# Two-layer transformer trunk with two attention kinds and RMS normalisation

A Trainium2 kernel in raw Bass, and a series of changes to it. Each change is traced through the code, then its result is given.

Each engine runs its own instruction stream, and all but set-up and the final output sit in a `Fori(0, DEPTH)` loop over the two layers. The sync engine streams weight tiles, the residual and the strips by DMA. The scalar engine makes the high parts of weights and activations, the softmax and the tanh gates; the vector and pool engines make the low parts, so each projection product is three matmuls into PSUM. Units of four slots (attention with a relative bias) or two slots (attention with rope and sinks) overlap the projections of one head pair with the attention of the pair before. Explicit semaphores such as `w_lo_done`, `proj_free`, `rows_done` and `y_hi_done` order all engines.

## The inputs

The reference program's inputs, by name, type and shape:

~~~text
x: float32 [1, 512, 2048]
norm_g: float32 [2, 2048]
w_in: float32 [2, 2048, 6400]
a_rel_bias: float32 [2, 16, 257]
b_sinks: float32 [2, 16]
w_out: float32 [2, 2048, 2048]
final_norm_g: float32 [2048]
~~~

## The kernel

This version passes the check below. Parts that the changes do not touch are left out, as marked.

~~~python
from contextlib import ExitStack
import numpy as np
import concourse.bass as bass
from concourse import mybir
F32 = mybir.dt.float32
F32R = mybir.dt.float32r
ALU = mybir.AluOpType
ACT = mybir.ActivationFunctionType
P = 128
SEQ = 512
D_MODEL = 2048
DEPTH = 2
HEAD_DIM = 64
CHUNK = 64
A_WIDTH = 1024
B_WIDTH = 1024
KV_WIDTH = 128
REL = 257
EPS = 1e-6
ROPE_THETA = 10000.0
SCALE = HEAD_DIM ** -0.5
NEG = -1e30
LOWEST = 3.0e38
KT = D_MODEL // P
QT = SEQ // P
PAIRS = A_WIDTH // P
PTS = 4
KC = KT // PTS
A_SLOTS = 4 * PAIRS
IN_TILES = (4 * A_WIDTH + 2 * B_WIDTH + 2 * KV_WIDTH) // P
OUT_TILES = D_MODEL // P
TILES = IN_TILES + OUT_TILES
W_PAD = 2
E_A = 8
E_B = 4
E_LAYER = PAIRS * (E_A + E_B)
V_LAYER = PAIRS + 1
ROPES = PAIRS + 1
ROWS_LAYER = 2 * (PAIRS - 1) * (PTS - 1)
PV_A = (6, 11)
PV_B = (5, 7)
TURN_A = tuple(range(2, 2 + E_A))
TURN_B = (2, 3, 5, 6)
N_SET = 7
X_TILES = (2, 2, 4, 4, 4)
X_FIRST = tuple(sum(X_TILES[:c]) for c in range(len(X_TILES)))
OUT_KS = (range(0, 3), range(3, 7), range(7, 10), range(10, KT - 1))
POOL_OUT = [2, 5, 8, 11, 14]
VECTOR_OUT = [k for k in range(KT) if k not in POOL_OUT]
EXT = 640
PT_STEP = 384
PT_B = 896
PT_COLS = 2 * PT_B
N_CONST = 5
def trunk(nc, xT, w, rb, sinks, gains, cos, sin, eye, flip, ext, xs, out):
    with ExitStack() as ctx:
        def sb(name, shape, dt=F32):
            return ctx.enter_context(nc.sbuf_tensor(name, shape, dt))
        def bank(name):
            return ctx.enter_context(nc.psum_tensor(name, [P, SEQ], F32))
        def sem(name):
            return ctx.enter_context(nc.semaphore(name))
# ... lines 63 to 85 left out
        gain_sb = sb("gain_sb", [P, (DEPTH + 1) * KT])
        nsink = sb("nsink", [P, DEPTH * 2 * PAIRS])
        psink = sb("psink", [P, DEPTH * 2 * PAIRS])
        psink_now = sb("psink_now", [P, 2])
        nsink_now = sb("nsink_now", [P, 2])
        eps_sb = sb("eps_sb", [P, 1])
        scrap = sb("scrap", [P, 2])
        nmax = sb("nmax", [P, 2, 2])
        psum_e = sb("psum_e", [P, 2, 2])
        sink_e = sb("sink_e", [P, 2, 2])
        denom = sb("denom", [P, 2, 2])
        rden = sb("rden", [P, 2, 2])
        t_q, t_k, t_sw, t_ot, t_gate, t_graw, t_cos = (temp[:, i, :] for i in range(7))
# ... lines 99 to 109 left out
        const_in = sem("const_in")
        gains_in = sem("gains_in")
        const_set = sem("const_set")
        rb_in = sem("rb_in")
        ext_made = sem("ext_made")
        ext_out = sem("ext_out")
        x_in = [sem(f"x_in{c}") for c in range(len(X_TILES))]
        w_in = [sem("w_in0"), sem("w_in1")]
        w_first = [sem(f"w_first{c}") for c in range(PTS - 1)] + [w_in[0]]
        x_ready = sem("x_ready")
        x_stored = sem("x_stored")
        h_hi_done = sem("h_hi_done")
        h_lo_done = sem("h_lo_done")
# ... lines 123 to 177 left out
        def tile0(L):
            return L * TILES
        def pair_a(L, a):
            return L * (2 * PAIRS) + a
        def pair_b(L, b):
            return L * (2 * PAIRS) + b + PAIRS
        def step_a(L, a):
            return L * E_LAYER + a * E_A
        def step_b(L, b):
            return L * E_LAYER + b * E_B + PAIRS * E_A
        def chunk(c):
            return slice(c * KC * P, (c + 1) * KC * P)
        def att_a(L, a):
            return "a", pair_a(L, a), L * V_LAYER + a, step_a(L, a), 0
        def att_b(L, b, kv):
            return "b", pair_b(L, b), L * V_LAYER + PAIRS, step_b(L, b), kv
        def xy_tile(j):
            if isinstance(j, int):
                return xy[:, j, :]
            return xy[:, bass.ds(j, 1), :].rearrange("p o s -> p (o s)")
# ... lines 198 to 202 left out
                              ap=[list(first.ap[0]), [PT_STEP, i + 1], [1, P]])
                return dst, ps[:, 0:(i + 1) * P].rearrange("p (k c) -> p k c", c=P)
            first = e // 2 * PT_B
            if e % 2 == 0:
                return pt[:, first:first + 384], ps[:, 0:384]
            return pt[:, first + 384:first + PT_B], ps[:, :]
        def carry_wait(eng):
            eng.sem_inc(carried, 1)
        @block.sync
        def _(sp):
            def prefetch(T, s):
                sp.wait_ge(w_lo_done, T * PTS + (s + 1) * PTS)
                sp.dma_start(w_raw[:, s % 2, :], w_v[bass.ds(T * P + (s + 2) * P, P), :]).then_inc(w_in[s % 2], 16)
            def load_strips(L, a):
                pair = ext[bass.ds((L * PAIRS + a) * 2, 2), :]
                top = bass.AP(tensor=pair.tensor, offset=pair.offset, ap=[[1, 64], [EXT, 2], [1, SEQ]])
                end = bass.AP(tensor=pair.tensor, offset=pair.offset + 64, ap=[[1, 64], [EXT, 2], [1, SEQ - CHUNK]])
                sp.dma_start(strips[0:64, :, :], top).then_inc(strips_in, 16)
                sp.dma_start(strips[64:P, :, 0:SEQ - CHUNK], end).then_inc(strips_in, 16)
            def load_residual(L, j, par):
                sp.dma_start(res[par], xs[bass.ds(L * (KT * P) + j * P, P), :]).then_inc(res_in[par], 16)
            def store_x(L, j):
                with sp.If(L < DEPTH - 1):
                    sp.wait_ge(x_ready, L * KT + (j + (KT + 1)))
                    sp.dma_start(xs[bass.ds(L * (KT * P) + (j + KT) * P, P), :], xy_tile(j)).then_inc(x_stored, 16)
            sp.dma_start(w_raw[:, 0, chunk(0)], w[0][:, chunk(0)]).then_inc(w_first[0], 16)
            sp.dma_start(gain_sb[:, :], gains).then_inc(gains_in, 16)
            for c, (k, n) in enumerate(zip(X_FIRST, X_TILES)):
                sp.dma_start(xy[:, k:k + n, :], xT_v[:, k:k + n, :]).then_inc(x_in[c], 16)
                if c + 1 < PTS:
                    sp.dma_start(w_raw[:, 0, chunk(c + 1)], w[0][:, chunk(c + 1)]).then_inc(w_first[c + 1], 16)
            for c, n in enumerate(X_TILES):
                if c == len(X_TILES) - 1:
                    sp.dma_start(w_raw[:, 1, :], w[1]).then_inc(w_in[1], 16)
                sp.wait_ge(x_in[c], 16)
                sp.sem_inc(x_ready, n)
            sp.dma_start(ext_sb[:, EXT - REL:EXT], rb).then_inc(rb_in, 16)
            sink_rows = bass.AP(tensor=sinks.tensor, offset=sinks.offset, ap=[[0, P], [1, DEPTH * 2 * PAIRS]])
            sp.dma_start(psink[:, :], sink_rows).then_inc(const_in, 16)
            for dst, src in ((cos_sb, cos), (sin_sb, sin), (eye_sb, eye), (flip_sb, flip)):
                sp.dma_start(dst[:, :], src).then_inc(const_in, 16)
            with sp.Fori(0, DEPTH) as L:
                T = tile0(L)
                for s in range(2):
                    prefetch(T, s)
                with sp.If(L < 1):
                    sp.dma_start(xs[0:D_MODEL, :], xT).then_inc(x_stored, 16)
                for s in range(2, 4):
# ... lines 251 to 259 left out
                with sp.Fori(1, PAIRS) as u:
                    for s in range(2):
                        prefetch(T + (u * 2 + (A_SLOTS + 2)), s)
                sp.wait_ge(q_done, pair_b(L, PAIRS))
                sp.wait_ge(x_stored, L * (16 * OUT_TILES) + 16)
                for s in range(2):
# ... lines 266 to 268 left out
                with sp.Fori(1, OUT_TILES // 2) as o:
                    for s in range(2):
                        sp.wait_ge(x_ready, L * KT + (o * 2 + (s + KT - 1)))
                        load_residual(L, o * 2 + s, s)
                        store_x(L, o * 2 + (s - 2))
# ... lines 274 to 276 left out
            for k in range(KT):
                if k in POOL_OUT:
                    sp.wait_ge(out_made[1], POOL_OUT.index(k) + 1)
                else:
                    sp.wait_ge(out_made[0], VECTOR_OUT.index(k) + 1)
                sp.dma_start(out[k * P:(k + 1) * P, :], xy[:, k, :]).then_inc(out_stored, 16)
            sp.wait_ge(out_stored, 16 * KT)
            sp.wait_ge(x_stored, 16 + (DEPTH - 1) * 16 * OUT_TILES)
        @block.tensor
        def _(pe):
            def product(dst, n, k, start, stop):
                wh = w_hi[:, n % 2, k * P:(k + 1) * P]
                wl = w_lo[:, n % 2, k * P:(k + 1) * P]
                pe.matmul(dst, wh, act_hi[:, k, :], start=start, stop=False)
                pe.matmul(dst, wh, act_lo[:, k, :], start=False, stop=False)
                return pe.matmul(dst, wl, act_hi[:, k, :], start=False, stop=stop)
            def project(T, s, pt, ks=None, ready=None, ps=None, count=False):
                ps = ps_proj[s % 2] if ps is None else ps
                ks = range(pt * KC, (pt + 1) * KC) if ks is None else ks
                for k in ks:
                    if k % KC == 0 or k == ks[0]:
                        pe.wait_ge(w_lo_done, T * PTS + (s * PTS + k // KC + 1))
                    if ready is not None:
                        ready(k)
                    last = k == KT - 1
                    mm = product(ps[:, :], s, k, k == 0, last)
                    if last:
                        mm.then_inc(proj_done, 1)
                if count:
                    mm.then_inc(rows_done, 1)
            def wait_bank(T, s):
                pe.wait_ge(proj_free, T + (s - 1))
            def turn_v(v):
                pe.wait_ge(proj_free, v)
                for t in range(QT):
                    mm = pe.transpose(ps_o[0][:, t * P:(t + 1) * P], t_v[:, t * P:(t + 1) * P], eye_sb[:, :])
                mm.then_inc(v_turned, 1)
            def scores_a(g, v, e0, e):
                h, i = divmod(e, QT)
# ... lines 316 to 323 left out
                pe.matmul(dst, qs, k_hi2[:, h, 0:n], start=True, stop=False)
                pe.matmul(dst, qs, k_lo2[:, h, 0:n], start=False, stop=True).then_inc(s_done, 1)
            def turn_a(e0, e):
                i = e % QT
                pe.wait_ge(normed, e0 + (e + 1))
                if e >= 2:
                    pe.wait_ge(pt_done, e0 + (e - 1))
                for kt in range(i + 1):
                    mm = pe.transpose(ps_t[e % 2][:, kt * P:(kt + 1) * P], probs[:, e % 2, kt * P:(kt + 1) * P],
                                      flip_sb[:, :])
                mm.then_inc(turned, 1)
            def values_a(v, e0, h):
                if h == 0:
# ... lines 337 to 384 left out
            def attend(att, p):
                if att is None:
                    return
                kind, g, v, e0, kv = att
                if kind == "a":
                    if p in PV_A:
                        values_a(v, e0, PV_A.index(p))
                    if p in TURN_A:
                        turn_a(e0, TURN_A.index(p))
                    if p < E_A:
                        scores_a(g, v, e0, p)
                else:
                    if p in TURN_B:
                        turn_b(e0, TURN_B.index(p))
                    if p in PV_B:
                        values_b(v, e0, PV_B.index(p), kv)
                    if p < E_B:
                        scores_b(g, v, e0, p, kv)
            def unit(T, slots, att, last_is_v):
                for s in range(slots):
                    wait_bank(T, s)
                    for pt in range(PTS):
                        p = s * PTS + pt
                        attend(att, p)
                        if last_is_v and p == 1:
                            turn_v(T)
                        project(T, s, pt, count=slots == 2 and s == 1 and pt < PTS - 1)
            def mean_square(L):
                for src, ready, count in ((acc[1], acc_done[1], L * (KT // 2 - 1) + (KT // 2 - 1)),
# ... lines 414 to 416 left out
                    for t in range(QT):
                        mm = pe.matmul(ps_s[0][:, t:t + 1], src[:, t * P:(t + 1) * P], ones_sb[:, 0:1],
                                       start=src is acc[1] and t == 0, stop=src is sq[1] and t == QT - 1,
                                       skip_group_check=True)
                mm.then_inc(ms_done, 1)
            def spread(L, ps):
                pe.wait_ge(root_done, L + 1)
                for t in range(QT):
                    mm = pe.matmul(ps[:, t * P:(t + 1) * P], r_cols[:, t:t + 1].to_broadcast([P, P]), eye_sb[:, :],
                                   start=True, stop=True)
                mm.then_inc(spread_done, 1)
            pe.sem_inc(proj_done, 1)
            pe.sem_inc(rows_done, PTS - 1)
            pe.wait_ge(const_set, N_SET)
            with pe.Fori(0, DEPTH) as L:
                T = tile0(L)
                for s in range(4):
                    if s == 3:
                        wait_bank(T, s)
                    for pt in range(PTS):
                        if s == 2 and pt == 1:
                            spread(L, ps_s[1])
                        project(T, s, pt, ready=(lambda k: pe.wait_ge(h_lo_done, L * KT + (k + 1))) if s == 0 else None,
                                ps=ps_o[0] if s == 2 else None)
                    if s == 1:
# ... lines 442 to 450 left out
                    unit(T + (u * 2 + (A_SLOTS + 2)), 2, att_b(L, u - 1, 1), False)
                O = T + IN_TILES
                last_att = att_b(L, PAIRS - 1, 1)
                def y_ready(k):
                    pe.wait_ge(y_lo_done[k % 2], L * (KT // 2) + (k // 2 + 1))
                wait_bank(O, 0)
                passes = [(k, part) for k in range(KT - 1) for part in ("hi", "lo of w")]
                passes += [(k, "lo") for k in range(KT - 1)]
                n = -(-len(passes) // PTS)
                for pt in range(PTS):
                    attend(last_att, pt)
                    for k, part in passes[pt * n:(pt + 1) * n]:
                        if part == "hi":
                            if k % KC == 0:
                                pe.wait_ge(w_lo_done, O * PTS + (k // KC + 1))
                            pe.wait_ge(y_hi_done, L * KT + (k + 1))
                        if part == "lo":
                            y_ready(k)
                        mm = pe.matmul(ps_proj[0][:, :], (w_lo if part == "lo of w" else w_hi)[:, 0, k * P:(k + 1) * P],
                                       (act_lo if part == "lo" else act_hi)[:, k, :],
                                       start=k == 0 and part == "hi", stop=False)
                mm.then_inc(part_done, 1)
                wait_bank(O, 1)
                for pt in range(PTS):
                    attend(last_att, PTS + pt)
                    project(O, 1, pt, ks=OUT_KS[pt])
                for s in range(2):
                    project(O, s, PTS - 1, ks=[KT - 1], ready=y_ready if s == 0 else None)
                with pe.Fori(1, OUT_TILES // 2) as o:
                    for s in range(2):
                        wait_bank(O + o * 2, s)
                        for pt in range(PTS):
# ... lines 483 to 487 left out
        def _(act):
            def copy(dst, src, scale=1.0):
                return nc.scalar.activation(dst, src, ACT.Copy, scale=scale)
            def split_w(T, s, c, part=None):
                if c == 0:
                    act.wait_ge(w_in[s % 2], T * 8 + ((s - s % 2) * 8 + 16))
                if part is not None and c == 0:
                    act.wait_ge(part_done, part + 1)
                if c == (0 if part is None else PTS - 1):
                    act.wait_ge(proj_done, T + s)
                copy(w_hi[:, s % 2, chunk(c)], w_raw[:, s % 2, chunk(c)]).then_inc(w_hi_done, 1)
            def hi_v_a(v):
                act.wait_ge(v_turned, v + 1)
                copy(v_st[:, 0:1024].rearrange("p (t r c) -> p t r c", t=QT, c=64)[:, :, 0::3, :],
                     ps_o[0][:, :].rearrange("p (t r c) -> p t r c", t=QT, c=64)).then_inc(v_hi_done, 1)
# ... lines 503 to 509 left out
            def hi_q(src_ready, g, reverse):
                src_ready()
                for h in range(2):
                    rows = slice(64 * h, 64 * h + 64)
                    dst = q_st[rows, h, :].rearrange("p (t c) -> p t c", t=QT)
                    src = t_q[rows, :].rearrange("p (t c) -> p t c", t=QT)
                    last = copy(dst, src[:, :, ::-1] if reverse else src, scale=SCALE)
                last.then_inc(q_hi_done, 1)
            def hi_k(src_ready):
                src_ready()
                for h in range(2):
                    for half in range(2):
                        last = copy(k_hi2[64 * half:64 * half + 64, h, :], t_k[64 * h:64 * h + 64, :])
                last.then_inc(k_hi_done, 1)
# ... lines 524 to 529 left out
            def softmax_a(e0, e, other):
# ... lines 531 to 536 left out
                act.wait_ge(rden_done, e0 + (e + 1))
                copy(row, row, scale=rden[:, e % 2, 0:1]).then_inc(normed, 1)
            def softmax_b(e0, e, other):
                h, j = divmod(e, 2)
# ... lines 541 to 552 left out
            def half_out(g, h):
                act.wait_ge(o_done, g * 2 + (h + 1))
                copy(t_ot[64 * h:64 * h + 64, :], ps_o[h][64 - 64 * h:128 - 64 * h, :]).then_inc(o_half, 1)
            def gate(T, s, g):
                act.wait_ge(proj_free, T + (s + 1))
                nc.scalar.activation(t_gate, t_graw, ACT.Tanh).then_inc(tanh_done, 1)
            def attend(att, p, other=lambda: None):
                kind, g, v, e0, kv = att
                steps, turn, pv = (E_A, TURN_A, PV_A) if kind == "a" else (E_B, TURN_B, PV_B)
                if p in turn:
                    hi_p(kind, g, e0, turn.index(p))
                if p in pv:
                    half_out(g, pv.index(p))
                if p < steps:
                    (softmax_a if kind == "a" else softmax_b)(e0, p, other)
                else:
                    other()
            def square(L, j, half, par):
                act.wait_ge(x_ready, L * KT + (j + 1))
                act.wait_ge(acc_done[par], L * (KT // 2 - par) + half)
                nc.scalar.activation(sq[par], xy_tile(j), ACT.Square).then_inc(sq_done, 1)
            def unit(T, L, slots, att, last, nxt, early={}):
                for s in range(slots):
                    for pt in range(PTS):
                        p = s * PTS + pt
                        if p == 7 and p in early:
                            early[p]()
                        attend(att, p, lambda: split_w(T, s + 1, pt))
                        if p == 1 and last == "va":
                            hi_v_a(att[2])
                        if p == 1 and last == "vb":
                            hi_v_b(att[2])
                        if p == 1 and att is not None:
                            gate(T, -4 if att[0] == "a" or last == "vb" else -1, att[1])
                        duties(T, L, p, nxt)
                        if p == 6 and p in early:
                            early[p]()
            def duties(T, L, p, nxt):
                kind, g, v = nxt
                if kind in ("a", "a_first"):
                    if p == (8 if kind == "a" else 10):
                        hi_q(lambda: act.wait_ge(proj_free, T + 2), g, True)
                    if p == 13:
                        hi_k(lambda: act.wait_ge(proj_free, T + 3))
                if kind == "b0":
                    if p == 10:
                        hi_q(lambda: act.wait_ge(rope_done, L * ROPES + 1), g, False)
                    if p == 14:
                        hi_k(lambda: act.wait_ge(rope_done, L * ROPES + 2))
                if kind == "b":
                    if p == 6:
                        hi_q(lambda: act.wait_ge(rope_done, v), g, False)
            def load_table(column):
                copy(scrap[:, column:column + 1], eps_sb[:, :])
            def root(L):
                act.wait_ge(ms_done, L + 1)
                nc.scalar.activation(r_cols[:, :], ps_s[0][:, 0:QT], ACT.Sqrt, scale=1.0 / D_MODEL,
                                     bias=eps_sb[:, 0:1]).then_inc(sqrt_done, 1)
            act.wait_ge(const_set, N_SET)
            load_table(0)
            act.wait_ge(gains_in, 16)
            act.wait_ge(w_first[0], 16)
            copy(w_hi[:, 0, chunk(0)], w_raw[:, 0, chunk(0)]).then_inc(w_hi_done, 1)
            with act.Fori(0, DEPTH) as L:
                T = tile0(L)
                load_table(1)
                for k in range(KT):
                    if k > 0 and k % KC == 0:
                        with act.If(L < 1):
                            act.wait_ge(w_first[k // KC], 16)
                            copy(w_hi[:, 0, chunk(k // KC)], w_raw[:, 0, chunk(k // KC)]).then_inc(w_hi_done, 1)
                    if k % KC == 0 and k // KC < PTS - 1:
                        act.wait_ge(rows_done, L * ROWS_LAYER + (k // KC + 1))
                    if k == KT - KC:
                        act.wait_ge(proj_done, T + 1)
                    act.wait_ge(x_ready, L * KT + (k + 1))
                    nc.scalar.activation(act_hi[:, k, :], xy[:, k, :], ACT.Copy,
                                         scale=gain_sb[:, bass.ds(L * KT + k, 1)]).then_inc(h_hi_done, 1)
                for s in range(4):
# ... lines 632 to 636 left out
                        split_w(T, s + 1, pt)
                    if s == 0:
                        with act.If(L > 0):
                            square(L, KT - 1, KT // 2 - 1, 1)
                        with act.If(L < 1):
                            for j in range(1, KT, 2):
                                if j >= 3:
                                    act.wait_ge(acc_done[1], j // 2)
                                nc.scalar.activation(sq[1], xy[:, j, :], ACT.Square).then_inc(sq_done, 2)
                with act.Fori(1, PAIRS) as u:
                    unit(T + u * 4, L, 4, att_a(L, u - 1), "va", ("a", pair_a(L, u), None))
                unit(T + A_SLOTS, L, 4, att_a(L, PAIRS - 1), "va", ("b0", pair_b(L, 0), None))
                unit(T + (A_SLOTS + 4), L, 2, att_b(L, 0, 0), "vb", ("b", pair_b(L, 1), L * ROPES + 3))
                with act.Fori(2, PAIRS // 2 + 1) as u:
                    unit(T + (u * 2 + (A_SLOTS + 2)), L, 2, att_b(L, u - 1, 0), "g",
                         ("b", pair_b(L, u), L * ROPES + (u + 2)))
                with act.Fori(PAIRS // 2 + 1, PAIRS - 1) as u:
                    unit(T + (u * 2 + (A_SLOTS + 2)), L, 2, att_b(L, u - 1, 1), "g",
                         ("b", pair_b(L, u), L * ROPES + (u + 2)))
                O = T + IN_TILES
                att = att_b(L, PAIRS - 1, 1)
                def hi_y(k):
                    if k % KC == 0 and k // KC < PTS - 1:
                        act.wait_ge(rows_done, L * ROWS_LAYER + (ROWS_LAYER // 2 + k // KC + 1))
                    if k == KT - KC:
                        act.wait_ge(proj_done, O + 1)
                    if k in (0, KT - 2, KT - 1):
                        act.wait_ge(y_done, pair_b(L, PAIRS - 1) + {0: -1, KT - 2: 0, KT - 1: 1}[k])
                    copy(act_hi[:, k, :], xy[:, k, :]).then_inc(y_hi_done, 1)
                def hi_ys(first, last):
                    for k in range(first, last):
                        hi_y(k)
                unit(O - 2, L, 2, att_b(L, PAIRS - 2, 1), "g", ("b", pair_b(L, PAIRS - 1), L * ROPES + (PAIRS + 1)),
                     {6: lambda: hi_ys(0, 4), 7: lambda: hi_ys(4, 8)})
                for p in range(2 * PTS):
                    if p < PTS:
                        other = (lambda: hi_ys(8, 10)) if p == 0 else (lambda: split_w(O, 1, p - 1))
                    else:
                        other = (lambda: None) if p == PTS else (lambda: split_w(O, 2, p - PTS - 1, L))
                    attend(att, p, other)
# ... lines 677 to 696 left out
            act.wait_ge(spread_done, DEPTH + 2)
            copy(rstd[:, :], ps_t[0][:, :]).then_inc(last_rstd_done, 1)
        @block.vector
        def _(dve):
            def low(dst, src, hi, scale=None):
                if scale is None:
                    return nc.vector.tensor_tensor(dst, src, hi, ALU.subtract)
                return nc.vector.scalar_tensor_tensor(out=dst, in0=src, scalar=scale, in1=hi, op0=ALU.mult,
                                                      op1=ALU.subtract)
            def split_w(T, s, c):
                dve.wait_ge(w_hi_done, T * PTS + (s * PTS + c + 1))
                low(w_lo[:, s % 2, chunk(c)], w_raw[:, s % 2, chunk(c)],
                    w_hi[:, s % 2, chunk(c)].bitcast(F32)).then_inc(w_lo_done, 1)
            def take(T, s, dst, scale=1.0, ps=None):
                dve.wait_ge(proj_done, T + (s + 2))
                nc.vector.scalar_tensor_tensor(out=dst, in0=(ps or ps_proj[s % 2])[:, :], scalar=scale, in1=rstd[:, :],
                                               op0=ALU.mult, op1=ALU.mult).then_inc(proj_free, 1)
            def swap(T, s, src):
                dve.wait_ge(proj_free, T + (s + 1))
                for r in range(4):
                    last = nc.vector.tensor_copy(t_sw[32 * r:32 * r + 32, :], src[32 * (r ^ 1):32 * (r ^ 1) + 32, :])
                last.then_inc(swapped, 1)
# ... lines 719 to 778 left out
            def lo_p(kind, e0, e):
                dve.wait_ge(pt_hi_done, e0 + (e + 1))
                dst, src = turned_views(kind, pt_lo[:, :], ps_t[e % 2], e)
                hi, _ = turned_views(kind, pt_hi[:, :].bitcast(F32), ps_t[e % 2], e)
                low(dst, src, hi).then_inc(pt_done, 1)
            def sum_halves(g, h, tile):
                dve.wait_ge(o_half, g * 2 + (h + 1))
                rows = slice(64 * h, 64 * h + 64)
                nc.vector.tensor_tensor(xy_rows(rows, tile), ps_o[h][rows, :], t_ot[rows, :],
                                        ALU.add).then_inc(o_sum, 1)
            def xy_rows(rows, j):
                if isinstance(j, int):
                    return xy[rows, j, :]
                return xy[rows, bass.ds(j, 1), :].rearrange("p o s -> p (o s)")
            def gated(g, tile):
                dve.wait_ge(o_sum, g * 2 + 2)
                dve.wait_ge(gate_done, g + 1)
                nc.vector.tensor_tensor(xy_tile(tile), xy_tile(tile), t_gate, ALU.mult).then_inc(y_done, 1)
            def gate(g):
                dve.wait_ge(tanh_done, g + 1)
                nc.vector.scalar_tensor_tensor(out=t_gate, in0=t_gate, scalar=1.0, in1=t_graw, op0=ALU.add,
                                               op1=ALU.mult).then_inc(gate_done, 1)
            def take_sinks(L, b):
                col = (L * PAIRS + b) * 2
                nc.vector.tensor_copy(nsink_now[:, :], nsink[:, bass.ds(col, 2)]).then_inc(sink_copied, 1)
                nc.vector.tensor_copy(psink_now[:, :], psink[:, bass.ds(col, 2)]).then_inc(sink_copied, 1)
                dve.wait_ge(sink_copied, col + 2)
            def attend(att, p, L, ab, tile, other=lambda: None):
                kind, g, v, e0, kv = att
                steps, turn, pv = (E_A, TURN_A, PV_A) if kind == "a" else (E_B, TURN_B, PV_B)
                if p < steps:
                    if kind == "a":
                        bias_a(v, L * PAIRS + ab, e0, p)
                    else:
                        bias_b(e0, p)
                if p in turn:
                    lo_p(kind, e0, turn.index(p))
                if p in pv:
                    h = pv.index(p)
                    sum_halves(g, h, tile)
                    if h == 1:
                        gated(g, tile)
                other()
                if p < steps:
                    invert(kind, e0, p, (L * PAIRS + ab) * E_B)
            def duties(T, L, p, nxt):
                kind, g, v, b = nxt
                if p == PTS and kind in ("a", "b0"):
                    take(T, 0, t_graw, 0.5)
                if kind == "a_first":
                    if p == 9:
                        dve.wait_ge(ext_out, 16)
                        take(T, 0, t_graw, 0.5)
                        take(T, 1, t_q)
                        lo_q(g, True)
                    if p == 12:
                        take(T, 2, t_k, ps=ps_o[0])
                    if p == 13:
                        lo_k(v)
                if kind == "a":
                    if p == 8:
                        take(T, 1, t_q)
                        lo_q(g, True)
                    if p == 12:
                        take(T, 2, t_k)
                    if p == 13:
                        lo_k(v)
                if kind == "b0":
                    if p == 10:
                        lo_q(g, False)
                    if p == 14:
                        lo_k(v)
                        take_sinks(L, b)
                if kind == "b":
                    if p == 6:
                        lo_q(g, False)
                        take_sinks(L, b)
            def unit(T, L, slots, att, ab, tile, last, nxt):
                for s in range(slots):
                    for pt in range(PTS):
                        p = s * PTS + pt
                        if p == 0 and last in ("va", "vb"):
                            take(T, -1, t_v)
                        if p == PTS and nxt[0] == "b":
                            take(T, 0, t_q)
                            swap(T, 0, t_q)
                        if p == 8 and nxt[0] == "b0":
                            take(T, 1, t_q)
                            swap(T, 1, t_q)
                        if p == 12 and nxt[0] == "b0":
                            take(T, 2, t_k)
                            swap(T, 2, t_k)
                        attend(att, p, L, ab, tile, lambda: split_w(T, s + 1, pt))
                        if p == 0 and last == "g":
                            take(T, -1, t_graw, 0.5)
                        if p == 1:
                            if last == "va":
                                lo_v_a(att[2])
                            if last == "vb":
                                lo_v_b(att[2])
                        if p == 2:
                            gate(att[1])
                        duties(T, L, p, nxt)
            def residual(L, j, half, par, n):
                dve.wait_ge(proj_done, n + 2)
                dve.wait_ge(res_in[par], (L * (OUT_TILES // 2) + half) * 16 + 16)
                nc.vector.tensor_tensor(xy_tile(j), ps_proj[par][:, :], res[par], ALU.add
                                        ).then_inc(x_ready, 1)
                dve.wait_ge(x_ready, L * KT + (KT + 1 + j))
                dve.sem_inc(proj_free, 1)
            def last_residual(L):
                dve.wait_ge(proj_done, tile0(L) + 1)
                dve.wait_ge(res_in[1], L * (OUT_TILES // 2 * 16))
                nc.vector.tensor_tensor(xy[:, KT - 1, :], ps_proj[1][:, :], res[1], ALU.add).then_inc(x_ready, 1)
                dve.wait_ge(x_ready, L * KT + KT)
                dve.sem_inc(proj_free, 1)
            def sum_odd(L, j, half):
                dve.wait_ge(sq_done, L * KT + (j + 1))
                if isinstance(half, int) and half == 0:
                    nc.vector.tensor_copy(acc[1], sq[1]).then_inc(acc_done[1], 1)
                else:
                    dve.wait_ge(acc_done[1], L * (KT // 2 - 1) + half)
                    nc.vector.tensor_tensor(acc[1], acc[1], sq[1], ALU.add).then_inc(acc_done[1], 1)
            def invert_root(L):
                dve.wait_ge(sqrt_done, L + 1)
                nc.vector.reciprocal(r_cols[:, :], r_cols[:, :]).then_inc(root_done, 1)
            def take_rstd(L):
                dve.wait_ge(spread_done, L + 1)
                nc.vector.tensor_copy(rstd[:, :], ps_s[1][:, :]).then_inc(rstd_done, 1)
                dve.wait_ge(rstd_done, L + 1)
            nc.vector.memset(ones_sb[:, :], 1.0).then_inc(const_set, 1)
            nc.vector.memset(eps_sb[:, :], EPS).then_inc(const_set, 1)
            nc.vector.memset(mask_b[0:64, 0:128], 0.0).then_inc(const_set, 1)
            nc.vector.memset(mask_b[64:P, 64:192], 0.0).then_inc(const_set, 1)
# ... lines 913 to 915 left out
            with dve.Fori(0, DEPTH) as L:
                T = tile0(L)
# ... lines 918 to 927 left out
                for s in range(4):
# ... lines 929 to 936 left out
                    if s == 0:
                        with dve.If(L < 1):
                            dve.wait_ge(rb_in, 16)
                            far = bass.AP(tensor=ext_sb.tensor, offset=ext_sb.offset + (EXT - REL),
                                          ap=[list(ext_sb.ap[0]), [0, EXT - REL]])
                            nc.vector.tensor_copy(ext_sb[:, 0:EXT - REL], far).then_inc(ext_made, 1)
                            dve.wait_ge(const_in, 16 * N_CONST)
                            nc.vector.tensor_scalar(nsink[:, :], psink[:, :], -1.0, None, ALU.mult).then_inc(nsink_set, 1)
                            dve.wait_ge(nsink_set, 1)
                            for j in range(1, KT - 2, 2):
                                sum_odd(0, j, j // 2)
                dve.wait_ge(x_stored, L * (16 * OUT_TILES) + 16)
                carry_wait(dve)
                with dve.Fori(1, PAIRS) as u:
                    unit(T + u * 4, L, 4, att_a(L, u - 1), u - 1, u - 1, "va", ("a", pair_a(L, u), L * V_LAYER + u, None))
                unit(T + A_SLOTS, L, 4, att_a(L, PAIRS - 1), PAIRS - 1, PAIRS - 1, "va",
                     ("b0", pair_b(L, 0), L * V_LAYER + PAIRS, 0))
# ... lines 954 to 962 left out
                O = T + IN_TILES
                att = att_b(L, PAIRS - 1, 1)
                def lo_y(k):
                    if k % 2:
                        dve.wait_ge(y_hi_done, L * KT + (k + 1))
                        low(act_lo[:, k, :], xy[:, k, :], act_hi[:, k, :].bitcast(F32)).then_inc(y_lo_done[1], 1)
                for p in range(2 * PTS):
                    def other():
# ... lines 971 to 1008 left out
        def _(pool):
            def sum_even(L, j, half):
                pool.wait_ge(sq_done, L * KT + (j + 1))
                if isinstance(half, int) and half == 0:
                    carry_wait(pool)
                    nc.gpsimd.tensor_copy(acc[0], sq[0]).then_inc(acc_done[0], 1)
                else:
                    pool.wait_ge(acc_done[0], L * (KT // 2) + half)
                    nc.gpsimd.tensor_tensor(acc[0], acc[0], sq[0], ALU.add).then_inc(acc_done[0], 1)
            def rope(n, src, r):
                pool.wait_ge(proj_free, n + 1)
                nc.gpsimd.tensor_tensor(t_cos, src, cos_sb[:, :], ALU.mult).then_inc(rope_cos, 1)
                pool.wait_ge(swapped, r + 1)
                nc.gpsimd.tensor_tensor(t_sw, t_sw, sin_sb[:, :], ALU.mult).then_inc(rope_cos, 1)
                pool.wait_ge(rope_cos, r * 2 + 2)
                nc.gpsimd.tensor_tensor(src, t_cos, t_sw, ALU.add).then_inc(rope_done, 1)
            for j in range(0, KT, 2):
                if j in X_FIRST:
                    pool.wait_ge(x_in[X_FIRST.index(j)], 16)
                dst = acc[0] if j == 0 else sq[0]
                if j >= 4:
                    pool.wait_ge(acc_done[0], j // 2)
                last = nc.gpsimd.tensor_tensor(dst, xy[:, j, :], xy[:, j, :], ALU.mult)
                if j == 0:
                    last.then_inc(acc_done[0], 1)
                else:
                    last.then_inc(sq_even_done, 1)
                    pool.wait_ge(sq_even_done, j // 2)
                    pool.wait_ge(acc_done[0], j // 2)
                    nc.gpsimd.tensor_tensor(acc[0], acc[0], sq[0], ALU.add).then_inc(acc_done[0], 1)
            pool.wait_ge(ext_made, 1)
            pool.dma_start(ext, ext_sb[:, :]).then_inc(ext_out, 16)
            pool.wait_ge(const_in, 16 * N_CONST)
            with pool.Fori(0, DEPTH) as L:
                B = tile0(L) + A_SLOTS
                rope(B + 1, t_q, L * ROPES)
                rope(B + 2, t_k, L * ROPES + 1)
                pool.wait_ge(turned, step_b(L, 0))
                carry_wait(pool)
                for c in (0, 256):
                    last = nc.gpsimd.memset(probs[:, :, c:c + CHUNK], 0.0)
# ... lines 1050 to 1052 left out
                for k in range(0, KT, 2):
                    pool.wait_ge(y_hi_done, L * KT + (k + 1))
                    nc.gpsimd.tensor_tensor(act_lo[:, k, :], xy[:, k, :], act_hi[:, k, :].bitcast(F32),
                                            ALU.subtract).then_inc(y_lo_done[0], 1)
                sum_even(L + 1, 0, 0)
                with pool.Fori(1, OUT_TILES // 2) as o:
                    sum_even(L + 1, o * 2, o)
            pool.wait_ge(last_rstd_done, 1)
            for i, k in enumerate(POOL_OUT):
                pool.wait_ge(gained, i + 1)
                nc.gpsimd.tensor_tensor(xy[:, k, :], xy[:, k, :], rstd[:, :], ALU.mult).then_inc(out_made[1], 1)
def tables():
    f32 = np.float32
    inv = f32(1.0) / (f32(ROPE_THETA) ** (np.arange(0, HEAD_DIM, 2, dtype=f32) / f32(HEAD_DIM)))
    ang = np.arange(SEQ, dtype=f32)[None, :] * inv[:, None]
    c, s = np.cos(ang).astype(f32), np.sin(ang).astype(f32)
    return np.concatenate([c, c, c, c]), np.concatenate([-s, s, -s, s])
# ... lines 1070 to 1082 left out
def kernel(**inputs):
# ... lines 1084 to 1106 left out
    args = [nc.dram_tensor(name, a.shape, mybir.dt.from_np(a.dtype), kind="ExternalInput").ap()
            for name, a in arrays.items()]
    ext = nc.dram_tensor("ext", (DEPTH * 2 * PAIRS, EXT), F32, kind="Internal").ap()
    xs = nc.dram_tensor("xs", ((DEPTH + 1) * D_MODEL, SEQ), F32, kind="Internal").ap()
    out = nc.dram_tensor("out", (D_MODEL, SEQ), F32, kind="ExternalOutput").ap()
# ... lines 1112 to 1115 left out
~~~

## The check

Each version is built for the chip and then run in the instruction-level simulator with its race detector on. The run must end, and the outputs must be finite and agree with the reference within bounds. A version can fail by a data race (a PSUM bank conflict among them), a semaphore race, a deadlock, NaN or inf, wrong values, a read of memory that it has not written, or a refusal by the build. The simulator fills memory that was never written with NaN and refuses most reads of bytes that still belong to an earlier tile.

## Change 1, to the kernel above

~~~diff
--- before.py
+++ after.py
@@ -206,6 +206,8 @@
             if e % 2 == 0:
                 return pt[:, first:first + 384], ps[:, 0:384]
             return pt[:, first + 384:first + PT_B], ps[:, :]
+        def sq_odd(j):
+            return sq[1] if j % 4 == 3 else probs[:, 0, :]
         def carry_wait(eng):
             eng.sem_inc(carried, 1)
         @block.sync
@@ -575,8 +577,6 @@
                 for s in range(slots):
                     for pt in range(PTS):
                         p = s * PTS + pt
-                        if p == 7 and p in early:
-                            early[p]()
                         attend(att, p, lambda: split_w(T, s + 1, pt))
                         if p == 1 and last == "va":
                             hi_v_a(att[2])
@@ -585,7 +585,7 @@
                         if p == 1 and att is not None:
                             gate(T, -4 if att[0] == "a" or last == "vb" else -1, att[1])
                         duties(T, L, p, nxt)
-                        if p == 6 and p in early:
+                        if p in early:
                             early[p]()
             def duties(T, L, p, nxt):
                 kind, g, v = nxt
@@ -640,9 +640,9 @@
                             square(L, KT - 1, KT // 2 - 1, 1)
                         with act.If(L < 1):
                             for j in range(1, KT, 2):
-                                if j >= 3:
-                                    act.wait_ge(acc_done[1], j // 2)
-                                nc.scalar.activation(sq[1], xy[:, j, :], ACT.Square).then_inc(sq_done, 2)
+                                if j >= 5:
+                                    act.wait_ge(acc_done[1], j // 2 - 1)
+                                nc.scalar.activation(sq_odd(j), xy[:, j, :], ACT.Square).then_inc(sq_done, 2)
                 with act.Fori(1, PAIRS) as u:
                     unit(T + u * 4, L, 4, att_a(L, u - 1), "va", ("a", pair_a(L, u), None))
                 unit(T + A_SLOTS, L, 4, att_a(L, PAIRS - 1), "va", ("b0", pair_b(L, 0), None))
@@ -650,7 +650,7 @@
                 with act.Fori(2, PAIRS // 2 + 1) as u:
                     unit(T + (u * 2 + (A_SLOTS + 2)), L, 2, att_b(L, u - 1, 0), "g",
                          ("b", pair_b(L, u), L * ROPES + (u + 2)))
-                with act.Fori(PAIRS // 2 + 1, PAIRS - 1) as u:
+                with act.Fori(PAIRS // 2 + 1, PAIRS) as u:
                     unit(T + (u * 2 + (A_SLOTS + 2)), L, 2, att_b(L, u - 1, 1), "g",
                          ("b", pair_b(L, u), L * ROPES + (u + 2)))
                 O = T + IN_TILES
@@ -666,8 +666,7 @@
                 def hi_ys(first, last):
                     for k in range(first, last):
                         hi_y(k)
-                unit(O - 2, L, 2, att_b(L, PAIRS - 2, 1), "g", ("b", pair_b(L, PAIRS - 1), L * ROPES + (PAIRS + 1)),
-                     {6: lambda: hi_ys(0, 4), 7: lambda: hi_ys(4, 8)})
+                hi_ys(0, 8)
                 for p in range(2 * PTS):
                     if p < PTS:
                         other = (lambda: hi_ys(8, 10)) if p == 0 else (lambda: split_w(O, 1, p - 1))
@@ -892,13 +891,13 @@
                 nc.vector.tensor_tensor(xy[:, KT - 1, :], ps_proj[1][:, :], res[1], ALU.add).then_inc(x_ready, 1)
                 dve.wait_ge(x_ready, L * KT + KT)
                 dve.sem_inc(proj_free, 1)
-            def sum_odd(L, j, half):
+            def sum_odd(L, j, half, src=sq[1]):
                 dve.wait_ge(sq_done, L * KT + (j + 1))
                 if isinstance(half, int) and half == 0:
-                    nc.vector.tensor_copy(acc[1], sq[1]).then_inc(acc_done[1], 1)
+                    nc.vector.tensor_copy(acc[1], src).then_inc(acc_done[1], 1)
                 else:
                     dve.wait_ge(acc_done[1], L * (KT // 2 - 1) + half)
-                    nc.vector.tensor_tensor(acc[1], acc[1], sq[1], ALU.add).then_inc(acc_done[1], 1)
+                    nc.vector.tensor_tensor(acc[1], acc[1], src, ALU.add).then_inc(acc_done[1], 1)
             def invert_root(L):
                 dve.wait_ge(sqrt_done, L + 1)
                 nc.vector.reciprocal(r_cols[:, :], r_cols[:, :]).then_inc(root_done, 1)
@@ -944,7 +943,7 @@
                             nc.vector.tensor_scalar(nsink[:, :], psink[:, :], -1.0, None, ALU.mult).then_inc(nsink_set, 1)
                             dve.wait_ge(nsink_set, 1)
                             for j in range(1, KT - 2, 2):
-                                sum_odd(0, j, j // 2)
+                                sum_odd(0, j, j // 2, sq_odd(j))
                 dve.wait_ge(x_stored, L * (16 * OUT_TILES) + 16)
                 carry_wait(dve)
                 with dve.Fori(1, PAIRS) as u:
~~~

The change sends alternate first-layer odd squares to probs[:, 0, :] through sq_odd, folds the scalar engine's peeled unit into the Fori, and runs hi_ys(0, 8) after it. Two things are to be checked: whether each square in sq[1] or probs[:, 0, :] is summed by sum_odd before that buffer is overwritten, and whether the folded unit and later hi_ys(0, 8) keep every wait satisfiable.

Squares 1, 5, 9 and 13 go to `probs[:, 0, :]`, squares 3, 7, 11 and 15 to `sq[1]`. `sum_odd(0, j, j // 2, sq_odd(j))` picks the same buffer and waits for `sq_done` at j + 1, which increments of 2 reach with square j. The sum of j - 4 raises `acc_done[1]` to j // 2 - 1, the count that square j waits for from j = 5. Square 15 stays in `sq[1]` for `mean_square`. That function waits for `acc_done[1]` at 7, the sum of 13, and layer 0's `rstd` and softmax rows rest on it. Each square is summed before its buffer is rewritten.

The Fori now ends with u = 7 at T + 48, which is `O - 2`, with `att_b(L, 6, 1)`, as in the peeled call. In layer 0 `hi_ys(0, 8)` waits for `rows_done` at 22 and 23. The count starts at 3 and seven two-slot units add three each; the last posts 22 and 23. `y_done` at 14 comes from unit u = 6. The tensor engine waits for `y_hi_done` only from tile `O`, so every wait is met.

Verdict: it passes the check.

Result: the version passed the check.

## Change 2, to the kernel above

~~~diff
--- before.py
+++ after.py
@@ -89,7 +89,7 @@
         psink_now = sb("psink_now", [P, 2])
         nsink_now = sb("nsink_now", [P, 2])
         eps_sb = sb("eps_sb", [P, 1])
-        scrap = sb("scrap", [P, 2])
+        scrap = sb("scrap", [P, 1])
         nmax = sb("nmax", [P, 2, 2])
         psum_e = sb("psum_e", [P, 2, 2])
         sink_e = sb("sink_e", [P, 2, 2])
@@ -602,20 +602,20 @@
                 if kind == "b":
                     if p == 6:
                         hi_q(lambda: act.wait_ge(rope_done, v), g, False)
-            def load_table(column):
-                copy(scrap[:, column:column + 1], eps_sb[:, :])
+            def load_table():
+                copy(scrap[:, :], eps_sb[:, :])
             def root(L):
                 act.wait_ge(ms_done, L + 1)
                 nc.scalar.activation(r_cols[:, :], ps_s[0][:, 0:QT], ACT.Sqrt, scale=1.0 / D_MODEL,
                                      bias=eps_sb[:, 0:1]).then_inc(sqrt_done, 1)
             act.wait_ge(const_set, N_SET)
-            load_table(0)
+            load_table()
             act.wait_ge(gains_in, 16)
             act.wait_ge(w_first[0], 16)
             copy(w_hi[:, 0, chunk(0)], w_raw[:, 0, chunk(0)]).then_inc(w_hi_done, 1)
             with act.Fori(0, DEPTH) as L:
                 T = tile0(L)
-                load_table(1)
+                load_table()
                 for k in range(KT):
                     if k > 0 and k % KC == 0:
                         with act.If(L < 1):
~~~

The change narrows scrap to one column and makes both load_table calls, before and inside the layer loop, write that same column. Two things are to be checked: whether the successive scalar-engine writes to scrap[:, :] are ordered in a way the race detector accepts, and whether no instruction depends on scrap holding two separate columns.

The first `load_table()` stands behind `act.wait_ge(const_set, N_SET)`; the second opens the first trip of `act.Fori(0, DEPTH)`. Between them are waits for `gains_in` and `w_first[0]` and one copy into `w_hi`. Both semaphores are raised by DMAs that the sync engine issues without waiting for the scalar engine. `load_table` attaches no `then_inc`, and the copy's `w_hi_done` is waited for by the vector engine in `split_w`. Nothing the scalar engine has waited for follows the first write. The Trainium skill, on its page "ScalarE: Activation LUTs", states that back-to-back ACTIVATEs overlap by about 93 ns, so issue order does not stand in for a wait. Two unordered writes meet in the one column of `scrap`, and the race detector refuses the second.

At the other place, both calls copy `eps_sb[:, :]`, a [P, 1] tile, so one column is wide enough. Both writes carry the same EPS, and either order leaves the same bytes. A chip would not be harmed; only the detector's rule is broken.

Verdict: it fails with a data race.

Result: the version failed with a data race.

~~~text
RaceCondition: Single-core race (core 0)
WRITE(scrap) without proper synchronization with prior op WRITE(scrap) which is Activation instruction #1, but this WRITE is only synchronized with Activation instructions through #0.
Prior Instruction I-2650 : ACT Activation wait:S[const_set]>=7 out=[dt.float32@scrap_set:[[1, 128], [1, 1]]] in=[dt.float32@eps_sb_set:[[1, 128], [1, 1]], 0, 1, 0] func=ActivationFunctionType.Copy 
Current Instruction I-2659 : ACT Activation out=[dt.float32@scrap_set:[[1, 128], [1, 1]]] in=[dt.float32@eps_sb_set:[[1, 128], [1, 1]], 0, 1, 0] func=ActivationFunctionType.Copy 
~~~

## Change 3, on top of change 1

~~~diff
--- before.py
+++ after.py
@@ -640,9 +640,9 @@
                             square(L, KT - 1, KT // 2 - 1, 1)
                         with act.If(L < 1):
                             for j in range(1, KT, 2):
-                                if j >= 5:
-                                    act.wait_ge(acc_done[1], j // 2 - 1)
-                                nc.scalar.activation(sq_odd(j), xy[:, j, :], ACT.Square).then_inc(sq_done, 2)
+                                if j >= 3:
+                                    act.wait_ge(acc_done[1], j // 2)
+                                nc.scalar.activation(sq[1], xy[:, j, :], ACT.Square).then_inc(sq_done, 2)
                 with act.Fori(1, PAIRS) as u:
                     unit(T + u * 4, L, 4, att_a(L, u - 1), "va", ("a", pair_a(L, u), None))
                 unit(T + A_SLOTS, L, 4, att_a(L, PAIRS - 1), "va", ("b0", pair_b(L, 0), None))
@@ -650,7 +650,7 @@
                 with act.Fori(2, PAIRS // 2 + 1) as u:
                     unit(T + (u * 2 + (A_SLOTS + 2)), L, 2, att_b(L, u - 1, 0), "g",
                          ("b", pair_b(L, u), L * ROPES + (u + 2)))
-                with act.Fori(PAIRS // 2 + 1, PAIRS) as u:
+                with act.Fori(PAIRS // 2 + 1, PAIRS - 1) as u:
                     unit(T + (u * 2 + (A_SLOTS + 2)), L, 2, att_b(L, u - 1, 1), "g",
                          ("b", pair_b(L, u), L * ROPES + (u + 2)))
                 O = T + IN_TILES
@@ -666,7 +666,8 @@
                 def hi_ys(first, last):
                     for k in range(first, last):
                         hi_y(k)
-                hi_ys(0, 8)
+                unit(O - 2, L, 2, att_b(L, PAIRS - 2, 1), "g", ("b", pair_b(L, PAIRS - 1), L * ROPES + (PAIRS + 1)),
+                     {6: lambda: hi_ys(0, 4), 7: lambda: hi_ys(4, 8)})
                 for p in range(2 * PTS):
                     if p < PTS:
                         other = (lambda: hi_ys(8, 10)) if p == 0 else (lambda: split_w(O, 1, p - 1))
~~~

The change returns the scalar engine's first-layer odd squares to sq[1] with the wait from j >= 3, and restores the peeled unit with its early hi_ys calls. Two things are to be checked: whether sum_odd, called with sq_odd(j), reads the buffer the scalar engine wrote for each j, and whether hi_ys(4, 8), run after attend at p == 7, keeps its waits satisfiable.

For j = 1 in layer 0 the scalar engine now writes `sq[1]` and raises `sq_done` to 2. The vector engine's call is still `sum_odd(0, j, j // 2, sq_odd(j))`, and `sq_odd(1)` is `probs[:, 0, :]`, because 1 % 4 is 1. With half 0 it waits for `sq_done` at 2 and issues `nc.vector.tensor_copy(acc[1], src)` from `probs`. The softmax rows that fill `probs` rest on `rstd`, whose `mean_square` waits for all seven odd sums, and pool's memset waits for `turned` at 64. Both come later, so the copy reads unwritten bytes and the simulator stops. A chip would sum leftovers in place of squares 1, 5, 9 and 13.

At the second place `hi_y(4)` waits in layer 0 for `rows_done` at 23: 3 at the start, 18 from six two-slot units, 2 from the unit at `O - 2`. The tensor engine posts those two at p = 4 and 5, before the p = 7 values that `half_out` needs. That wait is met; the first sum decides.

Verdict: it reads memory that it has not written, or goes out of bounds.

Result: the version read memory that it had not written, or went out of bounds.

~~~text
RuntimeError: Attempt to read data for sbuf tensor probs (id: 19) accessed memory that's uninitialized
~~~

## Change 4, on top of change 1

~~~diff
--- before.py
+++ after.py
@@ -650,7 +650,7 @@
                 with act.Fori(2, PAIRS // 2 + 1) as u:
                     unit(T + (u * 2 + (A_SLOTS + 2)), L, 2, att_b(L, u - 1, 0), "g",
                          ("b", pair_b(L, u), L * ROPES + (u + 2)))
-                with act.Fori(PAIRS // 2 + 1, PAIRS) as u:
+                with act.Fori(PAIRS // 2 + 1, PAIRS - 1) as u:
                     unit(T + (u * 2 + (A_SLOTS + 2)), L, 2, att_b(L, u - 1, 1), "g",
                          ("b", pair_b(L, u), L * ROPES + (u + 2)))
                 O = T + IN_TILES
@@ -666,7 +666,8 @@
                 def hi_ys(first, last):
                     for k in range(first, last):
                         hi_y(k)
-                hi_ys(0, 8)
+                unit(O - 2, L, 2, att_b(L, PAIRS - 2, 1), "g", ("b", pair_b(L, PAIRS - 1), L * ROPES + (PAIRS + 1)),
+                     {6: lambda: hi_ys(0, 4), 7: lambda: hi_ys(4, 8)})
                 for p in range(2 * PTS):
                     if p < PTS:
                         other = (lambda: hi_ys(8, 10)) if p == 0 else (lambda: split_w(O, 1, p - 1))
~~~

The change peels the scalar engine's last pair-B unit back out of the Fori and passes it hi_ys(0, 4) and hi_ys(4, 8) as early work. Two things are to be checked: whether hi_ys, run after duties at p == 6 and p == 7, overwrites act_hi only after rows_done permits, and whether the shortened Fori plus the unit at O - 2 covers each pair once.

In layer 0 `hi_y(0)`, at p = 6, waits for `rows_done` at 22, and `hi_y(4)`, at p = 7, for 23. The count starts at 3, and each two-slot unit adds three, on the last matmuls of chunks 0, 1 and 2 of its second slot. Six units make 21; the unit at `O - 2` posts 22 and 23 at the tensor engine's p = 4 and 5. That slot is tile `O - 1`, the last input projection, and the Trainium skill's page "TensorE: Matmul & The Clock Gate" states that matmuls complete in program order. Each overwrite of `act_hi` therefore follows the last read of the old chunk. `y_done` at 14 comes from unit u = 6, and `y_hi_done` is waited for by the tensor engine from tile `O`, so no circle forms.

`act.Fori(PAIRS // 2 + 1, PAIRS - 1)` gives u = 5 and 6: pairs 4 and 5 at T + 44 and T + 46. The unit at `O - 2`, T + 48, takes pair 6 and prepares pair 7, which the loop over `2 * PTS` attends. Pairs 0 to 3 stand at T + 36 to T + 42, so each pair occurs once.

Verdict: it passes the check.

Result: the version passed the check.
